# A change to a kernel

A Trainium2 kernel in raw Bass. Each change is traced through the code before it is run; then its result is given, and at the end why.

## The inputs

From the reference program:

~~~python
D_MODEL = 1024
BATCH = 1
SEQ = 512
DEPTH = 1
DEC_BATCH = 8
DEC_SEQ = 4
PAST_LEN = 4096
PAGE_SIZE = 128
N_HEADS_M = 4
HEAD_DIM_M = 256
D_MLSTM = N_HEADS_M * HEAD_DIM_M
MLSTM_CHUNK = 64
POOL_WINDOWS = (2, 4, 8, 16)
N_POOL_GROUPS = 4
POOL_GROUP_DIM = 128
D_POOL = N_POOL_GROUPS * POOL_GROUP_DIM
POOL_BUF = 15
N_EXPERTS = 16
N_EXPERT_GROUPS = 4
EXPERTS_PER_GROUP = N_EXPERTS // N_EXPERT_GROUPS
TOP_K = 2
D_EXPERT = 512
N_IN = 4 * D_MLSTM + 2 * N_HEADS_M + D_POOL + 2 * D_MODEL
ALPHA = (2 * DEPTH) ** 0.25
BETA = (8 * DEPTH) ** -0.25
LN_EPS = 1e-5
kernel_name = "xlstm_pool_moe_hybrid_step"
_drawn_inputs = setup_inputs
def setup_inputs(seed: int = 0) -> dict:
    key = jax.random.key(seed)
    ks = jax.random.split(key, 24)
    nrm = jax.random.normal
    H, dh = N_HEADS_M, HEAD_DIM_M
    forget_bias = jnp.linspace(3.0, 6.0, H)[None, :] + 0.1 * nrm(ks[7], (DEPTH, H))
    input_bias = 0.1 * nrm(ks[8], (DEPTH, H))
    return {
        "x_prompt": nrm(ks[0], (BATCH, SEQ, D_MODEL), jnp.float32),
        "x_sample": nrm(ks[1], (DEC_BATCH, DEC_SEQ, D_MODEL), jnp.float32),
        "state_C": nrm(ks[2], (DEPTH, DEC_BATCH, H, dh, dh), jnp.float32) * dh ** -0.5,
        "state_n": 0.5 * nrm(ks[3], (DEPTH, DEC_BATCH, H, dh), jnp.float32),
        "state_m": 0.5 * nrm(ks[4], (DEPTH, DEC_BATCH, H), jnp.float32),
        "state_pool": nrm(ks[5], (DEPTH, DEC_BATCH, POOL_BUF, D_POOL), jnp.float32),
        "w_in": nrm(ks[6], (DEPTH, D_MODEL, N_IN), jnp.float32) * D_MODEL ** -0.5,
        "b_gate": jnp.concatenate([input_bias, forget_bias], axis=-1).astype(jnp.float32),
        "hn_gain": 1.0 + 0.02 * nrm(ks[9], (DEPTH, H, dh), jnp.float32),
        "w_pool": nrm(ks[10], (DEPTH, N_POOL_GROUPS, POOL_GROUP_DIM, POOL_GROUP_DIM), jnp.float32) * POOL_GROUP_DIM ** -0.5,
        "pool_scale": 1.0 + 0.1 * nrm(ks[11], (DEPTH, D_POOL), jnp.float32),
        "w_proj_a": nrm(ks[12], (DEPTH, D_MLSTM, D_MODEL), jnp.float32) * D_MLSTM ** -0.5,
        "w_proj_b": nrm(ks[13], (DEPTH, D_POOL, D_MODEL), jnp.float32) * D_POOL ** -0.5,
        "w_out": nrm(ks[14], (DEPTH, D_MODEL, D_MODEL), jnp.float32) * (BETA * D_MODEL ** -0.5),
        "ln1_g": 1.0 + 0.02 * nrm(ks[15], (DEPTH, D_MODEL), jnp.float32),
        "ln1_b": 0.02 * nrm(ks[16], (DEPTH, D_MODEL), jnp.float32),
        "ln2_g": 1.0 + 0.02 * nrm(ks[17], (DEPTH, D_MODEL), jnp.float32),
        "ln2_b": 0.02 * nrm(ks[18], (DEPTH, D_MODEL), jnp.float32),
        "w_router": nrm(ks[19], (D_MODEL, N_EXPERTS), jnp.float32) * D_MODEL ** -0.5,
        "b_router": 0.01 * nrm(ks[20], (N_EXPERTS,), jnp.float32),
        "w_e_gate": nrm(ks[21], (DEPTH, N_EXPERTS, D_MODEL, D_EXPERT), jnp.float32) * D_MODEL ** -0.5,
        "w_e_up": nrm(ks[22], (DEPTH, N_EXPERTS, D_MODEL, D_EXPERT), jnp.float32) * D_MODEL ** -0.5,
        "w_e_down": nrm(ks[23], (DEPTH, N_EXPERTS, D_EXPERT, D_MODEL), jnp.float32) * (BETA * D_EXPERT ** -0.5),
    }
def setup_inputs(seed=0):
    import zlib
    import numpy as np
    out = dict(_drawn_inputs(seed))
    spreads = {}
    factors = {}
    for name, (base, spread) in spreads.items():
        noise = np.random.default_rng([zlib.crc32(name.encode()), seed]).standard_normal(out[name].shape)
        drawn = base * np.exp(spread * noise) if base else spread * noise
        out[name] = __import__('jax').numpy.asarray(drawn.astype(out[name].dtype))
    for name, factor in factors.items():
        out[name] = (out[name] * factor).astype(out[name].dtype)
    return out
~~~

## The kernel

This version passes the check below. Parts that the changes do not touch are left out, as marked.

~~~python
from contextlib import ExitStack
import concourse.bass as bass
from concourse import mybir
ALU = mybir.AluOpType
ACT = mybir.ActivationFunctionType
F32 = mybir.dt.float32
F32R = mybir.dt.float32r
BF16 = mybir.dt.bfloat16
I32 = mybir.dt.int32
U32 = mybir.dt.uint32
AX = mybir.AxisListType
P = 128
DM = 1024
SEQ, DB, DT = 512, 8, 4
NS = DB * DT
N = SEQ + NS
PT = SEQ // P
NT = PT + 1
HALF = N // 2
H, DH = 4, 256
NG, GD, BUF = 4, 128, 15
NE, EG, DE = 16, 4, 512
KT = DM // P
VW = DH + 2
ALPHA = 2.0 ** 0.25
EPS = 1e-5
FAR = -1e30
EXT = BUF + SEQ + DB * (BUF + DT)
CAP, QB = 96, 3
XTRA = 12
ROWS = [P] * PT + [NS]
CONST = {}
def _const_columns():
    at = 0
# ... lines 35 to 42 left out
RAW_SLOTS, SPLIT_SLOTS, SET = 3, 3, 6
CHUNK = 2048
# ... lines 45 to 75 left out
class Steps:
    def __init__(self, sem):
        self.sem, self.base, self.count, self.per, self.turn = sem, 0, 0, 0, 0
    def value(self):
        return self.turn * self.per + (self.base + self.count) if self.per else self.base + self.count
    def mark(self, ins):
        ins.then_inc(self.sem, 1)
        self.count += 1
        return self.value()
    def loop(self, turn, per):
        self.base, self.count, self.per, self.turn = self.base + self.count, 0, per, turn
    def end(self, turns):
        assert self.count == self.per, (self.count, self.per)
        self.base, self.count, self.per, self.turn = self.base + self.per * turns, 0, 0, 0
def build(nc, consts, x_prompt, x_sample, state_C, state_n, state_m, state_pool, w_in, b_gate, hn_gain, w_pool,
# ... lines 91 to 95 left out
    def sem(name):
        sems[name] = ctx.enter_context(nc.semaphore(name))
        return sems[name]
    x1_rows = nc.dram_tensor("x1_rows", [N, DM], F32).ap()
    nm_rows = nc.dram_tensor("nm_rows", [H, N], F32).ap()
    kv_rows = nc.dram_tensor("kv_rows", [H, P, KVW], F32).ap()
    y_slots = nc.dram_tensor("y_slots", [(NE + XTRA) * CAP, DM], F32).ap()
# ... lines 103 to 106 left out
    def place(name, shape, dt, offset):
        return nc.alloc_sbuf_tensor_at(name, shape, dt, offset=offset)
# ... lines 109 to 121 left out
    def lay(start, end, *items):
        out = []
        for name, shape, dt in items:
            out.append(place(name, shape, dt, start))
            start += size(shape, dt)
        assert start <= end, (items[-1][0], start - end)
        return out
    cst = keep("cst", [P, CW])
    def const(name, rows=P):
        a, w = CONST[name]
        return cst[0:rows, a:a + w]
# ... lines 133 to 146 left out
    nrows = keep("nrows", [64, P])
# ... lines 148 to 152 left out
    hmv = keep("hmv", [P, NT, 2])
    hve = keep("hve", [P, NT])
    hrs = keep("hrs", [P, NT])
# ... lines 156 to 159 left out
    lst = keep("lst", [P, NT, 2, 6])
# ... lines 161 to 166 left out
    XW = KT * N + 96
    r_xt = region(2 * XW * 4)
    r_ht = region(KT * N * 4)
# ... lines 170 to 173 left out
    XT_END, HT_END = r_xt + 2 * XW * 4, r1
    x_hi, x_lo = lay(r_xt, XT_END, ("x_hi", [P, XW], F32R), ("x_lo", [P, XW], F32R))
# ... lines 176 to 207 left out
    x1, lng, lnb = lay(r_xt, XT_END, ("x1", [P, NT, DM], F32), ("lng", [P, DM], F32), ("lnb", [P, DM], F32))
# ... lines 209 to 211 left out
    assert r_ht + SET * CHUNK * 4 <= r_moe and at_hi + SET * CHUNK * 4 <= at_raw
    at_route = at_raw + 2 * CHUNK * 4
    pairs = place("pairs", [P, NT * EG, 4, 4], F32, at_route)
    x1t = [place(f"x1t{i}", [P, KT, P], F32, at_route + i * DM * 4) for i in range(2)]
# ... lines 216 to 228 stand in the diff
        ("oh2", [P, 2, NT, CAP], BF16), ("diag", [P, NT, P], F32))
    lg, pr, tmp_r, sel, gate, pos = lay(
        r_moe + 9 * DM * 4 + 2 * NT * P * 2, end,
        *[(n, [P, NT, NE], F32) for n in ("lg", "pr", "tmp_r", "sel", "gate", "pos")])
# ... lines 233 to 236 left out
    xg, ys, sets = (xg0, xg1), (ys0, ys1), (set0, set1)
    last_hi = place("last_hi", [P, CHUNK], F32R, at_raw)
    last_lo = place("last_lo", [P, CHUNK], F32R, at_raw + CHUNK * 4)
    ya_rows = place("ya_rows", [P, PT, DM], F32, at_raw)
    ya_last = place("ya_last", [P, DM], F32, at_route)
# ... lines 242 to 247 stand in the diff
    def startup(i):
        b = i if i < PT else 1
        return psum[:, 2 * b:2 * b + 2, :]
    def summed(i):
        return psum[:, 2 * (i % PT):2 * (i % PT) + 2, :]
    def narrow(j):
        return psum[:, 4 + j % 2, :]
    def halves(j):
        return wide(j)[:, :, 0:HALF]
    def gate_up():
# ... lines 258 to 263 stand in the diff
        sem(n) for n in (
            "id_in", "cst_in", "par_in", "gate_in", "wg_in", "nn_in", "spn_in", "wp_in", "x1in", "ln_in", "wr_in"))
    x_in = [sem(f"x_in{i}") for i in range(NT)]
    raw_in = [sem(f"raw_in{i}") for i in range(RAW_SLOTS)]
    set_in = [[sem(f"set{p}_in{i}") for i in range(SET)] for p in range(2)]
    kv_out, ps_done, ps_ok, np_done, np_ok = (sem(n) for n in ("kv_out", "ps_done", "ps_ok", "np_done", "np_ok"))
    kv_in = [sem(f"kv_in{h}") for h in range(H)]
    c_in, c_out, cp_out, outs, m_out, n_out, pool_out = (
        sem(n) for n in ("c_in", "c_out", "cp_out", "outs", "m_out", "n_out", "pool_out"))
    w_hi, w_lo = sem("w_hi"), sem("w_lo")
    z_done, t_done, h_done = sem("z_done"), sem("t_done"), sem("h_done")
    z_free = [sem("z_free0"), sem("z_free1")]
    t_free = [sem("t_free0"), sem("t_free1")]
# ... lines 277 to 281 left out
        sem(n) for n in ("gate_m", "gate_l", "row_ok", "em_ok", "rows_dve"))
    ready = sem("ready")
    diag_ok, e_ok, n_ok, qm_ok, var_ok, rstd_ok, hn_ok, c_upd = (
        sem(n) for n in ("diag_ok", "e_ok", "n_ok", "qm_ok", "var_ok", "rstd_ok", "hn_ok", "c_upd"))
    sv_ok = sem("sv_ok")
    nm_ok, nm_out, bm_in = (sem(n) for n in ("nm_ok", "nm_out", "bm_in"))
    pt_ok, po_ok, pbh_ok, hg_ok, gh_ok, gl_ok, = (
        sem(n) for n in ("pt_ok", "po_ok", "pbh_ok", "hg_ok", "gh_ok",
                         "gl_ok", ))
    mt2_ok, mix_ok, mxh_ok, mxl_ok = (
        sem(n) for n in ("mt2_ok", "mix_ok", "mxh_ok", "mxl_ok"))
    lv_ok, lr_ok, x1_out, x1_ok = (sem(n) for n in ("lv_ok", "lr_ok", "x1_out", "x1_ok"))
    tq_done, xh_ok, xq_done, xq_ok = (sem(n) for n in ("tq_done", "xh_ok", "xq_done", "xq_ok"))
    sh_ok, se_ok, sel_ok, slot_ok, oh_ok, ix_done, idx_ok, xa_ok, bf_ok = (
        sem(n) for n in ("sh_ok", "se_ok", "sel_ok", "slot_ok", "oh_ok", "ix_done", "idx_ok", "xa_ok", "bf_ok"))
    xt_done, xt_ok, gu_done, dn_done, sig_ok, hs_ok, hi_done, ht_ok, ya_ok, yd_ok, y_out = (
        sem(n) for n in ("xt_done", "xt_ok", "gu_done", "dn_done", "sig_ok", "hs_ok", "hi_done", "ht_ok", "ya_ok",
                         "yd_ok", "y_out"))
# ... lines 300 to 306 stand in the diff
    dg_ok, xa2_ok, pc_ok, pf_ok = (sem(n) for n in ("dg_ok", "xa2_ok", "pc_ok", "pf_ok"))
    v2_ok, r2_ok, n2_ok, bias_out = (sem(n) for n in ("v2_ok", "r2_ok", "n2_ok", "bias_out"))
    def z_room(eng, j):
# ... lines 310 to 362 left out
    def dense_split_lo(eng, c):
        eng.wait_ge(w_hi, c + 1)
        slot = c % SPLIT_SLOTS
# ... lines 366 to 375 left out
    PB_AT = [0, 512, 896, 1152]
    block = ctx.enter_context(nc.Block())
    @block.sync
    def _(sp):
        def load_chunk(c, src, k=KT):
# ... lines 381 to 383 left out
            dst = raw[:, s, :].rearrange("p (k n) -> p k n", k=k)
# ... lines 385 to 436 left out
        for h in range(H):
# ... lines 438 to 449 left out
                load_state(h + 1)
            if h == 1:
                for i in range(PT):
# ... lines 453 to 458 stand in the diff
        store_sample_state(H - 1)
        w_b = w_proj_b[0].rearrange("(k p) n -> p k n", p=P)
        w_a = w_proj_a[0].rearrange("(k p) n -> p k n", p=P)
        load_chunk(C_PB, w_b[:, :, 0:512], k=4)
        t_evacuated(sp, T_NOUT)
        for dt in range(2):
            sp.dma_start(n_sample[0][:, :, dt * P:(dt + 1) * P].rearrange("b h d -> (b h) d"),
                         nrows[32 * dt:32 + 32 * dt, :]).then_inc(n_out, 16)
# ... lines 467 to 471 left out
        for t in range(1, 4):
            c = C_MIX + 3 * (t - 1)
            load_chunk(c, win(g0 + 256 * t))
            load_chunk(c + 1, win(g0 + DM + 256 * t))
            load_chunk(c + 2, w_a[:, :, 256 * t:256 * t + 256])
        w_o = w_out[0].rearrange("(k p) n -> p k n", p=P)
        for j in range(4):
# ... lines 479 to 485 stand in the diff
        sp.dma_start(lng[:], ln1_g[0].partition_broadcast(P)).then_inc(ln_in, 16)
        sp.dma_start(lnb[:], ln1_b[0].partition_broadcast(P)).then_inc(ln_in, 16)
        def load_gate_up(e, p, half):
            for n, wt in enumerate((w_e_gate, w_e_up)):
# ... lines 490 to 495 left out
        def reload_gate_up(e, p, used):
            for half in range(2):
                sp.wait_ge(gu_done, used + half)
# ... lines 499 to 505 left out
        for half in range(2):
            load_gate_up(0, 0, half)
        for half in range(2):
# ... lines 509 to 518 left out
        for half in range(2):
            load_gate_up(1, 1, half)
        for half in range(2):
# ... lines 522 to 526 left out
        sp.dma_start(lng[:], ln2_g[0].partition_broadcast(P)).then_inc(ln_in, 16)
        reload_gate_up(3, 1, 3)
        reload_down(2, 0, 1)
        with sp.Fori(2, NE // 2) as t:
            reload_gate_up(2 * t, 0, 4 * t - 3)
            reload_down(2 * t - 1, 1, 4 * t - 5)
# ... lines 533 to 556 stand in the diff
        sp.wait_ge(c_out, 32 * H)
        sp.wait_ge(cp_out, 16 * H)
    @block.gpsimd
    def _(pl):
        minus_half = const("half")
# ... lines 562 to 568 left out
        pl.wait_ge(cst_in, 16)
# ... lines 570 to 575 left out
        with nc.allow_non_contiguous_dma(reason="small parameters"):
            pl.dma_start(gain[:], hn_gain[0].rearrange("h (c p) -> p (h c)", p=P)).then_inc(par_in, 16)
            pl.dma_start(pscale[:], pool_scale[0].rearrange("(g p) -> p g", p=P)).then_inc(par_in, 16)
            pl.dma_start(brt[:], b_router.partition_broadcast(P)).then_inc(par_in, 16)
            pl.dma_start(wr[:], w_router.rearrange("(k p) n -> p k n", p=P)).then_inc(wr_in, 16)
        pl.wait_ge(ready, H)
# ... lines 582 to 588 stand in the diff
        for t in range(4):
            for c in range(2):
                z_evacuated(pl, Z["M", t, 2 + c])
                z_evacuated(pl, Z["PB", 2 * t + c])
                nc.gpsimd.tensor_tensor(sg[2 + c][:], sg[2 + c][:], yb[:, 2 * t + c, :], ALU.mult).then_inc(mt2_ok, 1)
        for n, i in enumerate(ROW_ORDER):
            r = ROWS[i]
            pl.wait_ge(lv_ok, n + 1)
            nc.gpsimd.tensor_tensor(hrs[0:r, i:i + 1], hve[0:r, i:i + 1], minus_half[0:r, 0:1],
                                    ALU.pow).then_inc(lr_ok, 1)
        def hold():
            nc.gpsimd.tensor_tensor(held[:], minus_half[0:1, 0:1], minus_half[0:1, 0:1], ALU.add
                                    ).then_inc(held_ok, 1)
        def gather(e):
            idx = bass.IndirectOffsetOnAxis(ap=idx_i[0:CAP, e:e + 1].bitcast(U32), axis=0)
            pl.indirect_dma_start(xg[e % 2][0:CAP], None, x1_rows, idx).then_inc(g_in[e % 2], 16)
        def store_y(e):
# ... lines 606 to 612 stand in the diff
        gather(0)
        pl.wait_ge(idx_ok, 2)
        gather(1)
        pl.wait_ge(y_out, 16 * (XTRA // 4))
        for e in range(2, NE):
            if e in OH_FIRST:
                pl.wait_ge(idx_ok, OH_FIRST.index(e) + 1)
            pl.wait_ge(xt_done, e - 1)
# ... lines 621 to 654 stand in the diff
        def inverse_root(i):
            r = ROWS[i]
            pl.wait_ge(v2_ok, i + 1)
            nc.gpsimd.tensor_tensor(hrs[0:r, i:i + 1], hve[0:r, i:i + 1], minus_half[0:r, 0:1],
                                    ALU.pow).then_inc(r2_ok, 1)
        inverse_root(0)
        for i in range(NT):
            r = ROWS[i]
            if i < NT - 1:
                inverse_root(i + 1)
# ... lines 665 to 670 stand in the diff
        def two(t):
            return t.rearrange("p (a n) -> p a n", a=2)
        for i in range(NT):
            r = ROWS[i]
# ... lines 675 to 695 left out
        def key(h, c):
# ... lines 697 to 699 left out
            nc.scalar.activation(kt[:, c, N:].rearrange("p (g n) -> p g n", g=3),
                                 halves(j)[:, 1, SEQ - HALF:].unsqueeze(1).to_broadcast([P, 3, NS]), ACT.Copy,
                                 scale=DH ** -0.5).then_inc(z_free[j % 2], 1)
# ... lines 703 to 737 left out
        def heads_out(h):
            for c in range(2):
                j = Z["S", h, c]
                ac.wait_ge(z_done, j + 1)
                dst, scale = ht[:, 2 * h + c, :], ch[h % 2][:, 15 + c:16 + c]
# ... lines 743 to 871 left out
        def prompt_states_out(first, end_):
            for g in range(first, end_):
                src, dst = prompt_state(g)
# ... lines 875 to 883 left out
        def gate_sigmoid(done):
            ac.wait_ge(gu_done, done)
            nc.scalar.activation(gs[:], gate_up()[:, :, 0, :], ACT.Sigmoid).then_inc(sig_ok, 1)
        def store_half(e, done):
            ac.wait_ge(dn_done, done)
            nc.scalar.copy(ys[e % 2][0:CAP, 0:512], psum[0:CAP, 4, :]).then_inc(ya_ok, 1)
# ... lines 890 to 902 left out
        for i in range(NT):
            r = ROWS[i]
            nc.scalar.mul(x1[0:r, i, :], x1[0:r, i, :], ALPHA).then_inc(xal_ok, 1)
        def turn(e, odd, last=False, y_used=None):
            gate_sigmoid(2 * e + 2)
            if not last:
                columns(e + 2)
            if y_used is not None:
                ac.wait_ge(*y_used)
            store_half(0 if odd else 1, 2 * e)
            hidden_columns(e + 1)
        turn(1, True)
        turn(2, False)
# ... lines 916 to 924 stand in the diff
                columns(j + (NE + 1))
                gate_sigmoid(2 * j + (2 * NE + 2))
                hidden_columns(j + (NE + 1))
# ... lines 928 to 942 stand in the diff
        st = Steps(dve)
        def step(ins):
            ve_.wait_ge(dve, st.mark(ins))
# ... lines 946 to 953 left out
        for i in range(NT):
            r = ROWS[i]
            ve_.wait_ge(x_hi_ok, i + 1)
            dst = lambda t: t[:, 0:KT * N].rearrange("p (k t) -> p k t", k=KT)[:, :, i * P:i * P + r]
# ... lines 958 to 1229 left out
        def mix(t):
# ... lines 1231 to 1239 left out
            for c in range(2):
                ve_.wait_ge(mxh_ok, 2 * t + c + 1)
                at = slice((2 * t + c) * N, (2 * t + c + 1) * N)
# ... lines 1243 to 1251 left out
        v.tensor_copy(before_b[:], const("before"))
        v.tensor_copy(ones_b[:], const("ones"))
        v.tensor_copy(tok_bf[:], const("tokid"))
        v.tensor_scalar(const("slot"), const("slot"), 1.0, None, ALU.add)
# ... lines 1256 to 1270 left out
        def last_rows(i):
            j = Z["T", i]
            rest = wide(j).rearrange("p b n -> p (b n)")
# ... lines 1274 to 1352 left out
                last = v.tensor_tensor(onehot[:, i, e0:e1], bc(const("slot")[:, 0:CAP], 1, [P, e1 - e0, CAP]),
                                       bc(tmp_r[:, i, e0:e1], 2, [P, e1 - e0, CAP]), ALU.is_equal)
# ... lines 1355 to 1358 left out
        def rows_of(g):
            e0, e1 = OH_FIRST[g], OH_FIRST[g + 1]
            ve_.wait_ge(ix_done, g + 1)
            found = psum[0:CAP, 7, 0:96 * (e1 - e0)].rearrange("p (e c) -> p e c", c=96)[:, :, 0:2]
# ... lines 1363 to 1377 left out
        def choice_gates():
# ... lines 1379 to 1382 left out
            step(choice(s1[:], s1[:], sel[:], ALU.mult))
            step(choice(lg[:], gate[:], s1[:], ALU.mult))
            step(v.tensor_reduce(gates_ab[:, 0, :], lg[:], AX.X, ALU.add))
# ... lines 1386 to 1391 stand in the diff
                step(v.scalar_tensor_tensor(ovf[:], cnt_v[:], float(CAP * k), ovf[:], ALU.is_gt, ALU.add))
            step(v.tensor_tensor_scan(incl[:], ovf[:], zero16[:], 0.0, ALU.add, ALU.add))
            step(v.tensor_tensor(obase[:], incl[:], ovf[:], ALU.subtract))
            step(v.tensor_tensor(obase[:], obase[:], const("expert"), ALU.subtract))
            step(v.tensor_scalar(obase[:], obase[:], 15.0, None, ALU.add))
        def result_rows():
# ... lines 1398 to 1409 left out
            v.tensor_copy(ctl[:], cnt_v[:, 0:XTRA + 1]).then_inc(xa_ok, 1)
        def silu(done):
            ve_.wait_ge(sig_ok, done + 1)
            ve_.wait_ge(dve, st.mark(v.tensor_tensor(gs[:], gate_up()[:, :, 0, :], gs[:], ALU.mult)))
            v.tensor_tensor(hs[:], gate_up()[:, :, 1, :], gs[:], ALU.mult).then_inc(hs_ok, 1)
        def store_half(e, done):
            ve_.wait_ge(dn_done, done)
            v.tensor_copy(ys[e % 2][0:CAP, 512:768], psum[0:CAP, 5, 0:256])
            for b in range(QB):
                last = v.tensor_copy(ys[e % 2][b * 32:b * 32 + 32, 768:DM], fourth_columns(b))
# ... lines 1420 to 1425 stand in the diff
                ve_.wait_ge(*y_used)
            store_half(0 if odd else 1, 2 * e)
        rows_of(2)
# ... lines 1429 to 1431 left out
        turn(2, False)
        rows_of(4)
        result_rows()
# ... lines 1435 to 1448 stand in the diff
                st.loop(j, 5)
                bx = rsx[:, 0:1]
                step(v.tensor_copy(bx, const("block")[:, bass.ds(j, 1)]))
# ... lines 1452 to 1454 left out
                    last = v.tensor_tensor(oh2[:, a], bc(const("slot")[:, 0:CAP], 1, [P, NT, CAP]),
                                           bc(dx[:, a, :], 2, [P, NT, CAP]), ALU.is_equal)
                last.then_inc(oh2_ok, 1)
                ve_.wait_ge(ix2_done, j + 1)
                step(v.tensor_copy(idx_f[0:CAP, 0:2], psum[0:CAP, 7, 0:2]))
                v.scalar_tensor_tensor(idx_c[0:CAP], idx_f[0:CAP, 1:2], float(P), idx_f[0:CAP, 0:1], ALU.mult, ALU.add
                                       ).then_inc(ix2_ok, 1)
# ... lines 1462 to 1496 stand in the diff
        ident = const("ident")
        def chunk(c, k, a, n, kk=KT):
            slot, w = c % SPLIT_SLOTS, CHUNK // kk
            at = slice(k * w + a, k * w + a + n)
# ... lines 1501 to 1524 left out
        def half(j, a, c, col_, rhs_hi, rhs_lo, kk=KT, ks=None):
# ... lines 1526 to 1562 left out
        head_sel = const("head_sel", H)
        for h in range(H):
            at = 3 * h * (NS + DB)
# ... lines 1566 to 1583 left out
        def keys_in(h, q):
# ... lines 1585 to 1588 left out
            for i in range(2 * q, min(2 * q + 2, NT)):
                for c in range(2):
                    at = (i % 2) * DH + c * P
# ... lines 1592 to 1604 left out
        def rows_out(h, t):
# ... lines 1606 to 1608 left out
            for i in range(t + 1):
                at = PB_AT[i] + (t - i) * P
# ... lines 1611 to 1638 left out
        def beside(h, n, a):
            if h < H - 1:
                unit, c, at = Z["QK"[n // 2], h + 1, n % 2], 3 * h + 3 + n // 2, (n % 2) * P
            else:
                unit, c, at = gate_unit(n)
            half(unit, a, c, at, x_hi, x_lo)
        for h in range(H):
# ... lines 1646 to 1671 left out
            for b in range(DB):
# ... lines 1673 to 1676 left out
                else:
                    unit, c, at = gate_unit(4 + b // 4)
# ... lines 1679 to 1835 left out
        mm(out[:, NE:NT * NE], before_b[:], chosen[:, NE:NT * NE], start=False, stop=True).then_inc(t_done, 1)
        def rows_of(g):
            pe.wait_ge(oh_ok, g + 1)
            if g:
                pe.wait_ge(idx_ok, g)
# ... lines 1841 to 1849 stand in the diff
        prompt_states(12, 19)
        rows_of(1)
        prompt_states(19, 6 * PT)
# ... lines 1853 to 1858 left out
        def up(p, loaded, half):
            for s in (2 * half, 2 * half + 1):
                pe.wait_ge(set_in[p][s], loaded)
            for k in range(4):
                kk = 4 * half + k
                for j in range(QB):
                    for b in range(QB + 1):
                        mine, at = (b, j) if b < QB else (j, QB)
                        w = sets[p][:, 2 * half:2 * half + 2, k * DE + at * P:k * DE + at * P + P]
# ... lines 1868 to 1874 stand in the diff
                for j in range(QB):
                    for b in range(QB + 1):
                        mine, at = (b, j) if b < QB else (j, QB)
                        h_ = hT[:, kk, 32 * mine:32 * mine + 32] if kk < QB else hT[:, mine, CAP:P]
                        w = sets[p][:, 4 + half, k * DM + 256 * at:k * DM + 256 * at + 256]
                        last = mm(results()[32 * b:32 * b + 32, 256 * j:256 * j + 256], h_, w,
                                  start=kk == 0 and j != 1, stop=kk == QB and j > 0)
            last.then_inc(dn_done, 1)
        def hidden_in():
            for j in range(QB):
                last = nc.tensor.transpose(psum[:, 6, j * P:(j + 1) * P], hs[:, j, :], ident)
            last.then_inc(hi_done, 1)
        pe.wait_ge(g_in[0], 16)
# ... lines 1888 to 1905 left out
        def turn(e, odd, loaded, down_loaded, next_rows, first=False):
            p = 1 if odd else 0
            pe.wait_ge(xt_ok, e + 1)
            for half in range(2):
                up(p, loaded, half)
            if next_rows is not None:
                pe.wait_ge(*next_rows)
                rows_in(0 if odd else 1)
            if first:
                pe.wait_ge(np_ok, 1)
            else:
                pe.wait_ge(yd_ok, e - 1)
                pe.wait_ge(ya_ok, e - 1)
            pe.wait_ge(ht_ok, e)
            for half in range(2):
                down(1 - p, down_loaded, half)
            pe.wait_ge(hs_ok, e + 1)
            hidden_in()
        turn(1, True, 16, 16, (g_in[0], 32), first=True)
# ... lines 1925 to 1927 left out
        turn(3, True, 32, 32, (g_in[0], 48))
        rows_of(5)
        with pe.Fori(2, NE // 2 - 1) as t:
# ... lines 1931 to 1942 stand in the diff
                pe.wait_ge(oh2_ok, j + 1)
                for a in range(2):
                    for i in range(NT):
# ... lines 1946 to 1948 left out
                pe.wait_ge(g_in[0], 16 * j + 16 * (NE // 2 + 1))
                rows_in(0)
                pe.wait_ge(xt_ok, j + (NE + 1))
                for half in range(2):
                    up(0, 16 * j + 16 * (NE // 2 + 1), half)
                pe.wait_ge(hs_ok, j + (NE + 1))
                hidden_in()
                pe.wait_ge(ht_ok, j + (NE + 1))
                pe.wait_ge(yd_ok, j + NE)
                pe.wait_ge(ya_ok, j + NE)
                for half in range(2):
# ... lines 1960 to 1989 stand in the diff
_OUTS = [(1, SEQ, DM), (DB, DT, DM), (1, 1, H, DH, DH), (1, 1, H, DH), (1, 1, H), (1, 1, BUF, NG * GD),
         (1, DB, H, DH, DH), (1, DB, H, DH), (1, DB, H), (1, DB, BUF, NG * GD)]
def _constants():
# ... lines 1993 to 2031 left out
~~~

## The check

Each version is built for the chip and then run in the instruction-level simulator with its race detector on. The run must end, and the outputs must be finite and agree with the reference within bounds. A version can fail by a data race, a semaphore race, a deadlock, NaN or inf, wrong values, a read of memory that it has not written, or a refusal by the build. The simulator fills memory that was never written with NaN and refuses most reads of bytes that still belong to an earlier tile.

## Change 1, to the kernel above

~~~diff
--- before.py
+++ after.py
@@ -216,13 +216,15 @@
     onehot = place("onehot", [P, NT, NE, CAP], BF16, at_raw)
     s1, selb = lay(at_route + DM * 4, at_route + CHUNK * 4, ("s1", [P, NT, NE], F32), ("selb", [P, NT, NE], BF16))
     assert NT * NE * CAP * 2 <= 2 * CHUNK * 4
-    rsm, rk, before_b, ones_b, gates_ab, dest_f, dx, cnt_v, ovf, incl, obase, zero16, idx_f, ovx, tok_bf, dest_i, idx_i, idx_c, ctl = lay(
+    rsm, rk, before_b, ones_b, gates_ab, dest_f, dx, cnt_v, ovf, incl, obase, zero16, idx_f, ovx, tok_bf, dest_i, idx_i, idx_c, ctl, oh14, named, tok_at, tok_f, gslot, rest = lay(
         after_ln, XT_END, ("rsm", [P, 6, NT * EG], F32), ("rk", [P, NT, NE], F32),
         ("before_b", [P, P], BF16), ("ones_b", [P, P], BF16), ("gates_ab", [P, 2, NT], F32), ("dest_f", [P, 2, NT], F32),
         ("dx", [P, 2, NT], F32), ("cnt_v", [P, NE], F32), ("ovf", [P, NE], F32), ("incl", [P, NE], F32),
         ("obase", [P, NE], F32), ("zero16", [P, NE], F32), ("idx_f", [P, 2 * NE], F32), ("ovx", [P, XTRA, NE], F32),
         ("tok_bf", [P, NT * 2], BF16), ("dest_i", [P, 2, NT], I32), ("idx_i", [P, NE], I32), ("idx_c", [P, 1], I32),
-        ("ctl", [P, XTRA + 1], I32))
+        ("ctl", [P, XTRA + 1], I32),
+        ("oh14", [P, N], F32), ("named", [P, NT, 3, 5], BF16), ("tok_at", [P, 2, NT], F32), ("tok_f", [P, 2], F32),
+        ("gslot", [P, 2], F32), ("rest", [P, NT, 2], F32))
     xg0, xg1, xt, gs, hs, hT, ys0, ys1, oh2, diag = lay(
         r_moe, end, ("xg0", [P, DM], F32), ("xg1", [P, DM], F32), ("xt", [P, KT, CAP], F32), ("gs", [P, QB, P], F32),
         ("hs", [P, QB, P], F32), ("hT", [P, QB, P], F32), ("ys0", [P, DM], F32), ("ys1", [P, DM], F32),
@@ -242,6 +244,9 @@
     ya = [ya_rows[:, i, :] for i in range(PT)] + [ya_last[:]]
     (ybk,) = lay(r_ht, r_moe, ("ybk", [P, NT, DM], F32))
     yb_ = [ybk[:, i, :] for i in range(NT)]
+    hT_last = place("hT_last", [P, QB, P], F32, r_ht + NT * DM * 4)
+    oh15 = place("oh15", [P, N], F32, at_route + DM * 4)
+    late = (oh14, oh15)
     psum = ctx.enter_context(nc.psum_tensor("psum", [P, 8, 512], F32))
     def wide(j):
         return psum[:, 2 * (j % 2):2 * (j % 2) + 2, :]
@@ -258,6 +263,8 @@
         return psum[:, 2:4, :].rearrange("p b n -> p (b n)")[:, 0:QB * 2 * P].rearrange("p (j q n) -> p j q n", j=QB, q=2)
     def results():
         return psum[:, 4:6, :].rearrange("p b n -> p (b n)")[:, 0:QB * 256]
+    def results_last():
+        return psum[:, 6:8, :].rearrange("p b n -> p (b n)")[:, 0:QB * 256]
     def fourth_columns(b):
         return results()[CAP:P, 256 * b:256 * b + 256]
     id_in, cst_in, par_in, gate_in, wg_in, nn_in, spn_in, wp_in, x1in, ln_in, wr_in = (
@@ -300,7 +307,8 @@
     g_in = [sem("g_in0"), sem("g_in1")]
     ys_out = [sem("ys_out0"), sem("ys_out1")]
     oh2_ok, ix2_done, ix2_ok, held_ok = (sem(n) for n in ("oh2_ok", "ix2_done", "ix2_ok", "held_ok"))
-    y15_out, last_out = sem("y15_out"), sem("last_out")
+    zero_out, ov_in = sem("zero_out"), sem("ov_in")
+    ROWS_AT = (5, 6, 7, 8, 10)
     ya_in = [sem(f"ya_in{i}") for i in range(NT)]
     yb_in = [sem(f"yb_in{i}") for i in range(NT)]
     xal_ok, dve_tail = sem("xal_ok"), sem("dve_tail")
@@ -453,6 +461,11 @@
                     sp.dma_start(y_prompt[0, i * P:(i + 1) * P, :], ln2_b[0].partition_broadcast(P)).then_inc(bias_out, 16)
                 sp.dma_start(y_sample.rearrange("b t d -> (b t) d"), ln2_b[0].partition_broadcast(NS)
                              ).then_inc(bias_out, 16)
+                sp.wait_ge(cst_in, 16)
+                for e in (NE - 2, NE - 1):
+                    for c in (0, 512):
+                        sp.dma_start(y_slots[e * CAP:(e + 1) * CAP, c:c + 512], const("head_sel")[32:32 + CAP, 0:512]
+                                     ).then_inc(zero_out, 16)
         sp.wait_ge(t_done, T_HEAD + 4 * T_PER_HEAD - 1)
         sp.dma_start(spn[:], state_pool[0].rearrange("b j c -> (b j) c")).then_inc(spn_in, 16)
         sp.dma_start(wp[:], w_pool[0].rearrange("g c e -> c g e")).then_inc(wp_in, 16)
@@ -479,7 +492,7 @@
             load_chunk(C_WO + j, w_o[:, :, 256 * j:256 * j + 256])
         sp.wait_ge(z_done, J_WO)
         sp.wait_ge(y_out, 16 * (XTRA // 4))
-        sp.wait_ge(y15_out, 16)
+        sp.wait_ge(zero_out, 64)
         for i in range(PT):
             sp.dma_start(x1[:, i, :], x_prompt[0, i * P:(i + 1) * P, :]).then_inc(x1in, 16)
         sp.dma_start(x1[0:NS, PT, :], x_sample.rearrange("b t d -> (b t) d")).then_inc(x1in, 16)
@@ -533,24 +546,22 @@
             reload_gate_up(2 * t + 1, 1, 4 * t - 1)
             reload_down(2 * t, 0, 4 * t - 3)
         reload_down(NE - 1, 1, 2 * NE - 5)
-        sp.wait_ge(ya_ok, NE)
-        sp.dma_start(y_slots[(NE - 1) * CAP:NE * CAP, 0:512], ys[1][0:CAP, 0:512]).then_inc(last_out, 16)
-        sp.wait_ge(yd_ok, NE)
-        sp.dma_start(y_slots[(NE - 1) * CAP:NE * CAP, 512:DM], ys[1][0:CAP, 512:DM]).then_inc(last_out, 16)
+        sp.wait_ge(np_ok, 1)
+        n_halves = n_prompt[0, 0].rearrange("h (t p) -> (h t) p", p=P)
+        for k in range(2):
+            sp.dma_start(n_halves[6 * k:6 + 2 * k, :], nrows[32 * k:32 * k + 6 - 4 * k, :]).then_inc(n_out, 16)
+        sp.wait_ge(outs, 16 * NT)
+        sp.wait_ge(cp_out, 16 * H)
         sp.wait_ge(xa_ok, 1)
         extra = sp.value_load(ctl[0:1, XTRA:XTRA + 1], min_val=0, max_val=XTRA)
         with sp.If(extra > 0):
+            sp.dma_start(lnb[:], ln2_b[0].partition_broadcast(P)).then_inc(ln_in, 16)
             with sp.Fori(0, XTRA) as j:
                 e = sp.value_load(ctl[0:1, bass.ds(j, 1)], min_val=0, max_val=NE - 1)
                 reload_gate_up(e, 0, 2 * j + (2 * NE - 1))
                 reload_down(e, 0, 2 * j + (2 * NE - 1))
             sp.nop()
         sp.nop()
-        sp.wait_ge(np_ok, 1)
-        n_halves = n_prompt[0, 0].rearrange("h (t p) -> (h t) p", p=P)
-        for k in range(2):
-            sp.dma_start(n_halves[6 * k:6 + 2 * k, :], nrows[32 * k:32 * k + 6 - 4 * k, :]).then_inc(n_out, 16)
-        sp.wait_ge(outs, 16 * NT)
         sp.wait_ge(pool_out, 32)
         sp.wait_ge(n_out, 64)
         sp.wait_ge(m_out, 32)
@@ -582,7 +593,6 @@
         for b in range(0, XTRA, 4):
             pl.dma_start(y_slots[(NE + b) * CAP:(NE + b + 4) * CAP, :].rearrange("(b p) d -> p b d", p=CAP),
                          x_hi[0:CAP, 0:4 * DM].bitcast(F32).rearrange("p (b d) -> p b d", b=4)).then_inc(y_out, 16)
-        pl.dma_start(y_slots[(NE - 1) * CAP:NE * CAP, :], x_hi[0:CAP, 0:DM].bitcast(F32)).then_inc(y15_out, 16)
         for h in range(H):
             pl.wait_ge(var_ok, h + 1)
             nc.gpsimd.tensor_tensor(hrs[:], hve[:], minus_half, ALU.pow).then_inc(rstd_ok, 1)
@@ -606,7 +616,7 @@
             pl.wait_ge(ya_ok, e + 1)
             pl.wait_ge(yd_ok, e + 1)
             pl.dma_start(y_slots[e * CAP:(e + 1) * CAP, :], ys[e % 2][0:CAP]).then_inc(ys_out[e % 2], 16)
-        pl.wait_ge(y15_out, 16)
+        pl.wait_ge(zero_out, 64)
         pl.wait_ge(idx_ok, 1)
         pl.wait_ge(x1_out, 16 * NT)
         pl.wait_ge(ps_done, 2)
@@ -621,34 +631,17 @@
             gather(e)
             if e >= 4:
                 store_y(e - 4)
-        for e in range(NE - 4, NE - 1):
+        for e in range(NE - 4, NE - 2):
             store_y(e)
-        hold()
-        extra = pl.value_load(ctl[0:1, XTRA:XTRA + 1], min_val=0, max_val=XTRA)
-        with pl.If(extra > 0):
-            with pl.Fori(0, XTRA) as j:
-                pl.wait_ge(ix2_ok, j + 1)
-                pl.wait_ge(held_ok, j + 1)
-                hold()
-                idx = bass.IndirectOffsetOnAxis(ap=idx_c[0:CAP].bitcast(U32), axis=0)
-                pl.indirect_dma_start(xg[0][0:CAP], None, x1_rows, idx).then_inc(g_in[0], 16)
-                pl.wait_ge(ya_ok, j + (NE + 1))
-                pl.wait_ge(yd_ok, j + (NE + 1))
-                pl.wait_ge(ys_out[0], 16 * NE // 2)
-                pl.dma_start(y_slots[bass.ds((j + NE) * CAP, CAP), :], ys[0][0:CAP]).then_inc(y_out, 16)
-                pl.wait_ge(y_out, 16 * j + 16 * (XTRA // 4 + 1))
-            pl.nop()
-        pl.nop()
         def gather_rows(a, buf, i):
             r = ROWS[i]
             idx = bass.IndirectOffsetOnAxis(ap=dest_i[0:r, a, i:i + 1].bitcast(U32), axis=0)
             pl.indirect_dma_start(buf[i][0:r], None, y_slots, idx).then_inc((ya_in, yb_in)[a][i], 16)
-        pl.wait_ge(ys_out[0], 16 * NE // 2)
+        pl.wait_ge(ys_out[0], 16 * (NE // 2 - 1))
         pl.wait_ge(ys_out[1], 16 * (NE // 2 - 1))
-        pl.wait_ge(dn_done, 2 * NE - 2)
         for i in range(NT):
             gather_rows(0, ya, i)
-        pl.wait_ge(last_out, 32)
+        pl.wait_ge(gu_done, 2 * NE - 2)
         for i in range(NT):
             gather_rows(1, yb_, i)
         pl.wait_ge(bias_out, 16 * NT)
@@ -665,6 +658,39 @@
             pl.wait_ge(n2_ok, i + 1)
             dst = y_prompt[0, i * P:(i + 1) * P, :] if i < PT else y_sample.rearrange("b t d -> (b t) d")
             pl.dma_start(dst, x1[0:r, i, :], accum_op=ALU.add).then_inc(outs, 16)
+        hold()
+        extra = pl.value_load(ctl[0:1, XTRA:XTRA + 1], min_val=0, max_val=XTRA)
+        with pl.If(extra > 0):
+            pl.wait_ge(outs, 16 * NT)
+            for e in (NE - 2, NE - 1):
+                store_y(e)
+            pl.wait_ge(ys_out[0], 16 * NE // 2)
+            pl.wait_ge(ys_out[1], 16 * NE // 2)
+            with pl.Fori(0, XTRA) as j:
+                pl.wait_ge(ix2_ok, j + 1)
+                pl.wait_ge(held_ok, j + 1)
+                hold()
+                idx = bass.IndirectOffsetOnAxis(ap=idx_c[0:CAP].bitcast(U32), axis=0)
+                pl.indirect_dma_start(xg[0][0:CAP], None, x1_rows, idx).then_inc(g_in[0], 16)
+                pl.wait_ge(ya_ok, j + (NE + 1))
+                pl.wait_ge(yd_ok, j + (NE + 1))
+                pl.dma_start(y_slots[bass.ds((j + NE) * CAP, CAP), :], ys[0][0:CAP]).then_inc(y_out, 16)
+                pl.wait_ge(y_out, 16 * j + 16 * (XTRA // 4 + 1))
+            for i in range(NT):
+                r = ROWS[i]
+                pl.dma_start(xg[1][0:r], x1_rows[i * P:i * P + r, :]).then_inc(ov_in, 16)
+                for a in range(2):
+                    idx = bass.IndirectOffsetOnAxis(ap=dest_i[0:r, a, i:i + 1].bitcast(U32), axis=0)
+                    pl.indirect_dma_start(ya[a][0:r], None, y_slots, idx).then_inc(ov_in, 16)
+                pl.wait_ge(v2_ok, NT + i + 1)
+                nc.gpsimd.tensor_tensor(hrs[0:r, i:i + 1], hve[0:r, i:i + 1], minus_half[0:r, 0:1],
+                                        ALU.pow).then_inc(r2_ok, 1)
+                pl.wait_ge(n2_ok, NT + i + 1)
+                dst = y_prompt[0, i * P:(i + 1) * P, :] if i < PT else y_sample.rearrange("b t d -> (b t) d")
+                pl.dma_start(dst, xg[1][0:r]).then_inc(outs, 16)
+                pl.wait_ge(outs, 16 * (NT + i) + 16)
+            pl.nop()
+        pl.nop()
     @block.scalar
     def _(ac):
         st = Steps(act)
@@ -916,9 +942,23 @@
         with ac.Fori(1, NE // 2 - 1) as t:
             turn(2 * t + 1, True, y_used=(ys_out[0], 16 * t))
             turn(2 * t + 2, False, y_used=(ys_out[1], 16 * t))
-        turn(NE - 1, True, True, y_used=(ys_out[0], 16 * (NE // 2 - 1)))
+        gate_sigmoid(2 * NE)
+        ac.wait_ge(hi_done, NE)
+        nc.scalar.copy(hT_last[:], psum[:, 6, 0:QB * P].rearrange("p (q t) -> p q t", q=QB)).then_inc(ht_ok, 1)
+        ac.wait_ge(ys_out[0], 16 * (NE // 2 - 1))
+        store_half(0, 2 * NE - 2)
+        nc.scalar.copy(ys[0][0:CAP, 512:768], psum[0:CAP, 5, 0:256])
+        for b in range(QB):
+            last = nc.scalar.copy(ys[0][b * 32:b * 32 + 32, 768:DM], fourth_columns(b))
+        last.then_inc(yd_ok, 1)
         ac.wait_ge(ys_out[1], 16 * (NE // 2 - 1))
-        store_half(1, 2 * NE)
+        ac.wait_ge(dn_done, 2 * NE)
+        nc.scalar.copy(ys[1][0:CAP, 0:768], results_last()[0:CAP, 0:768]).then_inc(ya_ok, 1)
+        for i in range(NT):
+            r = ROWS[i]
+            ac.wait_ge(pf_ok, i + 1)
+            ac.wait_ge(r2_ok, i + 1)
+            nc.scalar.activation(x1[0:r, i, :], x1[0:r, i, :], ACT.Copy, scale=hrs[0:r, i:i + 1]).then_inc(n2_ok, 1)
         extra = ac.value_load(ctl[0:1, XTRA:XTRA + 1], min_val=0, max_val=XTRA)
         with ac.If(extra > 0):
             with ac.Fori(0, XTRA) as j:
@@ -928,15 +968,6 @@
                 store_half(0, 2 * j + (2 * NE + 2))
             ac.nop()
         ac.nop()
-        for i in range(NT):
-            r = ROWS[i]
-            nc.scalar.activation(diag[0:r, i, 0:r], const("ident", r)[:, 0:r], ACT.Copy, scale=gates_ab[0:r, 1, i:i + 1]
-                                 ).then_inc(dg_ok, 1)
-        for i in range(NT):
-            r = ROWS[i]
-            ac.wait_ge(pf_ok, i + 1)
-            ac.wait_ge(r2_ok, i + 1)
-            nc.scalar.activation(x1[0:r, i, :], x1[0:r, i, :], ACT.Copy, scale=hrs[0:r, i:i + 1]).then_inc(n2_ok, 1)
     @block.vector
     def _(ve_):
         v = nc.vector
@@ -1386,6 +1417,17 @@
             step(choice(rk[:], sel[:], s1[:], ALU.subtract))
             step(choice(lg[:], gate[:], rk[:], ALU.mult))
             step(v.tensor_reduce(gates_ab[:, 1, :], lg[:], AX.X, ALU.add))
+            part = lambda k: named[:, :, 1:3, 2 + k:3 + k].rearrange("p i e o -> p i (e o)")
+            v.memset(named[:, :, 0, 2:5], 0.0)
+            numbers = const("tokid").rearrange("p (i q) -> p i q", q=2)
+            for e in range(3):
+                last = v.tensor_copy(named[:, :, e, 0:2], numbers)
+            step(last)
+            step(v.tensor_copy(part(0), gate[:, :, NE - 2:NE]))
+            step(v.tensor_tensor(rest[:], gate[:, :, NE - 2:NE], part(0), ALU.subtract))
+            step(v.tensor_copy(part(1), rest[:]))
+            step(v.tensor_tensor(rest[:], rest[:], part(1), ALU.subtract))
+            step(v.tensor_copy(part(2), rest[:]))
         def extra_blocks():
             step(v.tensor_scalar(ovf[:], cnt_v[:], float(CAP), None, ALU.is_gt))
             for k in range(2, -(-N // CAP)):
@@ -1420,6 +1462,20 @@
             last.then_inc(yd_ok, 1)
         silu(0)
         choice_gates()
+        def late_slots():
+            found = psum[0:CAP, 7, 96:3 * 96].rearrange("p (e c) -> p e c", c=96)[:, :, 2:5]
+            step(v.tensor_reduce(gslot[0:CAP], found, AX.X, ALU.add))
+            step(v.tensor_copy(tok_f[0:CAP], idx_i[0:CAP, NE - 2:NE]))
+            for i in range(NT):
+                last = v.tensor_scalar(tok_at[0:CAP, :, i:i + 1].rearrange("p e o -> p (e o)"), tok_f[0:CAP],
+                                       float(1 - P * i), None, ALU.add)
+            step(last)
+            for q, oh in enumerate(late):
+                for i in range(NT):
+                    r = ROWS[i]
+                    last = v.tensor_scalar(oh[0:CAP, P * i:P * i + r], const("slot", CAP)[:, 0:r], tok_at[0:CAP, q, i:i + 1],
+                                           gslot[0:CAP, q:q + 1], ALU.is_equal, ALU.mult)
+            step(last)
         def turn(e, odd, y_used=None):
             silu(e)
             if y_used is not None:
@@ -1435,14 +1491,63 @@
         turn(3, True, y_used=(ys_out[0], 16))
         rows_of(5)
         turn(4, False, y_used=(ys_out[1], 16))
+        ve_.wait_ge(idx_ok, 6)
+        late_slots()
         with ve_.Fori(2, NE // 2 - 1) as t:
             st.loop(t - 2, 2)
             turn(2 * t + 1, True, y_used=(ys_out[0], 16 * t))
             turn(2 * t + 2, False, y_used=(ys_out[1], 16 * t))
             st.end(NE // 2 - 3)
-        turn(NE - 1, True, y_used=(ys_out[0], 16 * (NE // 2 - 1)))
+        tail = Steps(dve_tail)
+        def step2(ins):
+            ve_.wait_ge(dve_tail, tail.mark(ins))
+        def add_first(i):
+            r = ROWS[i]
+            ve_.wait_ge(xal_ok, i + 1)
+            ve_.wait_ge(ya_in[i], 16)
+            v.scalar_tensor_tensor(x1[0:r, i, :], ya[i][0:r], gates_ab[0:r, 0, i:i + 1], x1[0:r, i, :], ALU.mult, ALU.add
+                                   ).then_inc(xa2_ok, 1)
+        def add_second(i):
+            r = ROWS[i]
+            ve_.wait_ge(xa2_ok, i + 1 if i < PT else ROWS_AT[PT] - 1)
+            ve_.wait_ge(yb_in[i], 16)
+            v.scalar_tensor_tensor(x1[0:r, i, :], yb_[i][0:r], gates_ab[0:r, 1, i:i + 1], x1[0:r, i, :], ALU.mult, ALU.add
+                                   ).then_inc(xa2_ok, 1)
+        silu(NE - 1)
+        for i in range(2):
+            add_first(i)
+        add_first(2)
+        add_first(3)
+        add_second(0)
         ve_.wait_ge(ys_out[1], 16 * (NE // 2 - 1))
-        store_half(1, 2 * NE)
+        ve_.wait_ge(dn_done, 2 * NE)
+        for b in range(QB):
+            last = v.tensor_copy(ys[1][b * 32:b * 32 + 32, 768:DM], results_last()[CAP:P, 256 * b:256 * b + 256])
+        last.then_inc(yd_ok, 1)
+        add_second(1)
+        ve_.wait_ge(ln_in, 48)
+        def stats(i):
+            r = ROWS[i]
+            ve_.wait_ge(pc_ok, i + 1)
+            for q in range(2):
+                last = v.bn_stats(lst[0:r, i, q, :], summed(i)[0:r, q, :])
+            step2(last)
+            step2(v.bn_aggr(hmv[0:r, i, :], lst[0:r, i].rearrange("p q s -> p (q s)")))
+            v.tensor_scalar(hve[0:r, i:i + 1], hmv[0:r, i, 1:2], EPS, None, ALU.add).then_inc(v2_ok, 1)
+        def centred(i):
+            r = ROWS[i]
+            v.scalar_tensor_tensor(x1[0:r, i, :], summed(i)[0:r].rearrange("p b n -> p (b n)"), hmv[0:r, i, 0:1],
+                                   lng[0:r, :], ALU.subtract, ALU.mult).then_inc(pf_ok, 1)
+        stats(0)
+        for i in range(NT):
+            centred(i)
+            if i < 2:
+                add_second(i + 2)
+            if i == 2:
+                add_first(PT)
+                add_second(PT)
+            if i < NT - 1:
+                stats(i + 1)
         extra = ve_.value_load(ctl[0:1, XTRA:XTRA + 1], min_val=0, max_val=XTRA)
         with ve_.If(extra > 0):
             with ve_.Fori(0, XTRA) as j:
@@ -1462,35 +1567,23 @@
                 silu(j + NE)
                 store_half(0, 2 * j + (2 * NE + 2))
                 st.end(XTRA)
+            ve_.wait_ge(ln_in, 64)
+            for i in range(NT):
+                r, acc = ROWS[i], xg[1][0:ROWS[i]]
+                ve_.wait_ge(ov_in, 48 * i + 48)
+                step(v.tensor_scalar(acc, acc, ALPHA, None, ALU.mult))
+                for a in range(2):
+                    step(v.scalar_tensor_tensor(acc, ya[a][0:r], gates_ab[0:r, a, i:i + 1], acc, ALU.mult, ALU.add))
+                for b in range(2):
+                    last = v.bn_stats(lst[0:r, i, b, :], acc[:, 512 * b:512 * b + 512])
+                step(last)
+                step(v.bn_aggr(hmv[0:r, i, :], lst[0:r, i].rearrange("p q s -> p (q s)")))
+                v.tensor_scalar(hve[0:r, i:i + 1], hmv[0:r, i, 1:2], EPS, None, ALU.add).then_inc(v2_ok, 1)
+                step(v.scalar_tensor_tensor(acc, acc, hmv[0:r, i, 0:1], lng[0:r], ALU.subtract, ALU.mult))
+                ve_.wait_ge(r2_ok, NT + i + 1)
+                v.scalar_tensor_tensor(acc, acc, hrs[0:r, i:i + 1], lnb[0:r], ALU.mult, ALU.add).then_inc(n2_ok, 1)
             ve_.nop()
         ve_.nop()
-        tail = Steps(dve_tail)
-        def step2(ins):
-            ve_.wait_ge(dve_tail, tail.mark(ins))
-        for i in range(NT):
-            r = ROWS[i]
-            ve_.wait_ge(xal_ok, i + 1)
-            ve_.wait_ge(ya_in[i], 16)
-            v.scalar_tensor_tensor(x1[0:r, i, :], ya[i][0:r], gates_ab[0:r, 0, i:i + 1], x1[0:r, i, :], ALU.mult, ALU.add
-                                   ).then_inc(xa2_ok, 1)
-        ve_.wait_ge(ln_in, 48)
-        def stats(i):
-            r = ROWS[i]
-            ve_.wait_ge(pc_ok, i + 1)
-            for q in range(2):
-                last = v.bn_stats(lst[0:r, i, q, :], summed(i)[0:r, q, :])
-            step2(last)
-            step2(v.bn_aggr(hmv[0:r, i, :], lst[0:r, i].rearrange("p q s -> p (q s)")))
-            v.tensor_scalar(hve[0:r, i:i + 1], hmv[0:r, i, 1:2], EPS, None, ALU.add).then_inc(v2_ok, 1)
-        def centred(i):
-            r = ROWS[i]
-            v.scalar_tensor_tensor(x1[0:r, i, :], summed(i)[0:r].rearrange("p b n -> p (b n)"), hmv[0:r, i, 0:1],
-                                   lng[0:r, :], ALU.subtract, ALU.mult).then_inc(pf_ok, 1)
-        stats(0)
-        for i in range(NT):
-            centred(i)
-            if i < NT - 1:
-                stats(i + 1)
     @block.tensor
     def _(pe):
         mm = nc.tensor.matmul
@@ -1841,9 +1934,14 @@
             for e in range(OH_FIRST[g], OH_FIRST[g + 1]):
                 for i in range(NT):
                     at = 96 * (e - OH_FIRST[g])
-                    last = mm(psum[0:CAP, 7, at:at + 96].rearrange("p (a q) -> p a q", a=48), onehot[:, i, e, :],
-                              tok_bf[:, 2 * i:2 * i + 2].unsqueeze(1).to_broadcast([P, 48, 2]),
-                              start=i == 0, stop=i == NT - 1)
+                    if e < NE - 3:
+                        last = mm(psum[0:CAP, 7, at:at + 96].rearrange("p (a q) -> p a q", a=48), onehot[:, i, e, :],
+                                  tok_bf[:, 2 * i:2 * i + 2].unsqueeze(1).to_broadcast([P, 48, 2]),
+                                  start=i == 0, stop=i == NT - 1)
+                    else:
+                        last = mm(psum[0:CAP, 7, at:at + 95].rearrange("p (a q) -> p a q", a=19), onehot[:, i, e, :],
+                                  named[:, i, e - (NE - 3), :].unsqueeze(1).to_broadcast([P, 19, 5]),
+                                  start=i == 0, stop=i == NT - 1)
             last.then_inc(ix_done, 1)
         prompt_states(8, 12)
         rows_of(0)
@@ -1868,7 +1966,7 @@
                         last = mm(gate_up()[32 * b:32 * b + 32, j], xt[:, kk, 32 * mine:32 * mine + 32], w,
                                   start=kk == 0 and j != 1, stop=kk == KT - 1 and j > 0)
             last.then_inc(gu_done, 1)
-        def down(p, loaded, half):
+        def down(p, loaded, half, hT=hT, results=results):
             pe.wait_ge(set_in[p][4 + half], loaded)
             for k in range(2):
                 kk = 2 * half + k
@@ -1931,12 +2029,44 @@
             turn(2 * t, False, 16 * t + 16, 16 * t, (g_in[1], 16 * t + 16))
             turn(2 * t + 1, True, 16 * t + 16, 16 * t + 16, (g_in[0], 16 * t + 32))
         turn(NE - 2, False, 8 * NE, 8 * NE - 16, (g_in[1], 8 * NE))
-        turn(NE - 1, True, 8 * NE, 8 * NE, None)
+        pe.wait_ge(xt_ok, NE)
+        for half in range(2):
+            up(1, 8 * NE, half)
+        pe.wait_ge(yd_ok, NE - 2)
+        pe.wait_ge(ya_ok, NE - 2)
+        pe.wait_ge(ht_ok, NE - 1)
+        down(0, 8 * NE, 0)
+        pe.wait_ge(hs_ok, NE)
+        hidden_in()
+        down(0, 8 * NE, 1)
         pe.wait_ge(ht_ok, NE)
-        pe.wait_ge(yd_ok, NE - 1)
-        pe.wait_ge(ya_ok, NE - 1)
         for half in range(2):
-            down(1, 8 * NE, half)
+            down(1, 8 * NE, half, hT_last, results_last)
+        def own_rows(i, first=True):
+            r = ROWS[i]
+            pe.wait_ge(xa2_ok, ROWS_AT[i])
+            if i >= PT:
+                pe.wait_ge(pf_ok, i - PT + 1)
+            for b in range(2):
+                mm(summed(i)[0:r, b, :], ident[0:r, 0:r], x1[0:r, i, b * 512:b * 512 + 512], start=first, stop=False)
+        def add_late(i, q, first=False):
+            r = ROWS[i]
+            pe.wait_ge(ya_ok, NE - 1 + q)
+            pe.wait_ge(yd_ok, NE - 1 + q)
+            for b in range(2):
+                last = mm(summed(i)[0:r, b, :], late[q][0:CAP, P * i:P * i + r], ys[q][0:CAP, b * 512:b * 512 + 512],
+                          start=first, stop=q == 1)
+            if q:
+                last.then_inc(pc_ok, 1)
+        for i in range(2):
+            add_late(i, 0, True)
+        for i in range(2):
+            own_rows(i, False)
+            add_late(i, 1)
+        for i in range(2, NT):
+            own_rows(i)
+            add_late(i, 0)
+            add_late(i, 1)
         extra = pe.value_load(ctl[0:1, XTRA:XTRA + 1], min_val=0, max_val=XTRA)
         with pe.If(extra > 0):
             with pe.Fori(0, XTRA) as j:
@@ -1960,30 +2090,6 @@
                     down(0, 16 * j + 16 * (NE // 2 + 1), half)
             pe.nop()
         pe.nop()
-        def sum_start(i):
-            r = ROWS[i]
-            pe.wait_ge(xa2_ok, i + 1)
-            if i >= PT:
-                pe.wait_ge(pf_ok, i - PT + 1)
-            for q in range(2):
-                mm(summed(i)[0:r, q, :], ident[0:r, 0:r], x1[0:r, i, q * 512:q * 512 + 512], start=True, stop=False)
-        def sum_end(i):
-            r = ROWS[i]
-            pe.wait_ge(dg_ok, i + 1)
-            pe.wait_ge(yb_in[i], 16)
-            for q in range(2):
-                last = mm(summed(i)[0:r, q, :], diag[0:r, i, 0:r], yb_[i][0:r, q * 512:q * 512 + 512], start=False,
-                          stop=True)
-            last.then_inc(pc_ok, 1)
-        pe.wait_ge(dg_ok, 1)
-        for i in range(PT - 1):
-            sum_start(i)
-        sum_end(0)
-        sum_start(PT - 1)
-        for i in range(1, PT):
-            sum_end(i)
-        sum_start(PT)
-        sum_end(PT)
 _INS = ["x_prompt", "x_sample", "state_C", "state_n", "state_m", "state_pool", "w_in", "b_gate", "hn_gain", "w_pool",
         "pool_scale", "w_proj_a", "w_proj_b", "w_out", "ln1_g", "ln1_b", "ln2_g", "ln2_b", "w_router", "b_router",
         "w_e_gate", "w_e_up", "w_e_down"]
~~~

### Trace

1. Hunks in order.
- Layout: adds `oh14`, `named`, `tok_at`, `tok_f`, `gslot`, `rest` after `ctl`. `hT_last` goes at `r_ht + NT*DM*4`, `oh15` at `at_route + DM*4`, and `results_last` on banks 6 and 7.
- Semaphores: `zero_out` and `ov_in` replace `y15_out` and `last_out`; `ROWS_AT` is added.
- SP: zeroes `y_slots` of experts 14 and 15; the tail is reordered and `lnb` is loaded on overflow.
- Pool: stores stop at expert 13, gather waits change, and the overflow path moves last and recomputes rows.
- ScalarE: expert 14's whole result is copied to `ys[0]`, and columns 0:768 of expert 15 to `ys[1]`. It increments `ya_ok` and `yd_ok`.
- VectorE: builds `named` and the late matrices, adds gathered rows, and stores the last quarter of expert 15.
- TensorE: five-column index products, a reordered tail, and `own_rows`/`add_late` in banks `2*(i%4)`.

2. Space after the layer-norm rows. The region is 2*4448*4 = 35584 bytes; `x1`, `lng` and `lnb` take 28672, leaving 6912 if `after_ln` follows them directly. The old items total 2828. The new ones are 2176+150+40+8+8+40 = 2422. The sum is 5250, and rounding 25 items to 32 bytes adds at most 775. It fits. `named` is 150 bytes, so alignment of `tok_at` rests on `size`, which is left out.

3. Does `hT_last` or `ybk` overwrite live weights? Set 0 starts at `r_ht` with 8192-byte slots. `ybk` covers bytes 0 to 20480, and `hT_last` covers 20480 to 22016, all in gate/up slots 0 to 2. Expert 14's `up` ends at `gu_done` 30. The second gathers wait `pl.wait_ge(gu_done, 2 * NE - 2)`, which is 30. `hT_last` waits for `hi_done` 16, later on TensorE. The down weights are in slots 4 and 5. This closes.

4. Index products. Columns 96:288 require experts 13, 14, 15 in group 5; `OH_FIRST` is left out. Each product writes 19*5 = 95 columns, and the read takes offsets 2:5. `named` is finished in `choice_gates` before `silu(1)`, while TensorE reaches group 5 after `turn(3)` and its `hs_ok` 4. Three bf16 parts sum to the gate. An empty slot gives gate 0, so its row is zero. `const("slot")` was raised by 1, matching `float(1 - P * i)`.

5. Are the late matrices ready? `late_slots` ends with `step(last)`, long before `silu(15)`, and TensorE waits `hs_ok` 16 before `add_late`. `oh15` overlays `s1` and `x1t[1]`, whose printed use is earlier. The widths of `slot` and `head_sel` are left out.

6. Banks in the tail. Expert 15's transposes use bank 6; ScalarE copies them, then TensorE passes `pe.wait_ge(ht_ok, NE)` before writing banks 6 and 7. In the final evacuation ScalarE reads partitions 0:96 and VectorE 96:128. The Trainium skill's PSUM page permits simultaneous accesses to different quadrants of a bank. `add_late` for i=0,1 uses banks 0 to 3, after `xt_ok` 16 and `hs_ok` 16. Banks 4 to 7 are rewritten only after `ya_ok` 16 and `yd_ok` 16. Row 4 reuses banks 0 and 1 after `pf_ok` 1. No collision appears.

7. The `xa2_ok` counts. First additions 0..3 give 1..4; second additions 0, 1, 2, 3 give 5, 6, 7, 8; row 4 gives 9 and 10. `ROWS_AT` is (5,6,7,8,10), and row 4's second addition waits 9. Trip i=0 emits `centred(0)`, `add_second(2)`, `stats(1)`; the last needs row 1 only at 6. Trip i=2 emits both row 4 additions before `stats(3)`. No cycle.

8. The `ya_ok` and `yd_ok` counts. `turn(14)` stores expert 13 and leaves both at 14. ScalarE then does `store_half(0, 2 * NE - 2)`, giving `ya_ok` 15. After four further copies, `last.then_inc(yd_ok, 1)` is meant as `yd_ok` 15. VectorE, after `ve_.wait_ge(dn_done, 2 * NE)`, copies expert 15's quarter and also does `last.then_inc(yd_ok, 1)`, meant as 16. Until now the printed main-path increments of `yd_ok` came from VectorE. Does something order ScalarE's increment before VectorE's?

9. Trace of VectorE's prerequisites. `silu(15)` needs `sig_ok` 16, which ScalarE emits before its expert 14 stores. The first additions need gathers, issued after `ys_out` 112 on both semaphores, meaning experts through 13. `add_second(0)` needs `gu_done` 30 and a gather. `ys_out[1]` 112 is expert 13. `dn_done` 32 needs TensorE's last `down`.

10. Trace of that `down`. TensorE passes `ya_ok`/`yd_ok` 14, `ht_ok` 15, `hs_ok` 16, then `ht_ok` 16. ScalarE emits `ht_ok` 16 at the `hT_last` copy, before it waits for `ys_out[0]` and starts `store_half(0, ...)`. The last `down` writes banks 6 and 7, so it has no wait on the evacuation of banks 4 and 5. It can reach `dn_done` 32 while ScalarE is anywhere in its expert 14 copies. No edge from ScalarE's fifteenth `yd_ok` increment reaches VectorE.

11. The consuming wait. `add_late(0, 0, True)` waits `ya_ok` 15 and `yd_ok` 15, then reads all columns of `ys[0]`. Count `yd_ok` from 14. ScalarE's first copy gives `ya_ok` 15. If VectorE increments next, `yd_ok` is 15 and TensorE proceeds while ScalarE still writes columns 512:1024. If ScalarE increments first, the same wait is met by the right producer. Does `ya_ok` cover this? No: it is raised before the 512:768 and 768:DM copies. The wait at 16 needs both increments, but it follows the first read.

12. How likely is the wrong order in time? ScalarE can begin when `dn_done` is 30, and VectorE must await two more halves plus additions, so usual timing favours ScalarE. That is duration, not an ordering edge. The previous code kept engine halves separate and had one producer of `yd_ok` at this point.

13. Remaining places. `zero_out` reaches 64 from four transfers and both waits ask for 64. The overflow path stores experts 14 and 15 after all `outs`, and waits both `ys_out` at 128. `ln_in` reaches 64 only after SP has waited `outs` 80, which follows the waits at 48. `ov_in` adds 48 per trip, and the pool waits for `outs` before the next trip. No earlier fault appears.

14. Weighing. Layout, banks, weight overlays and row sums close on the printed lines. The open place is `yd_ok`: two engines increment it without mutual order, and TensorE's wait for 15 can be met by either. The underlying overlap on `ys[0]` would be a data race on the unfavourable schedule, but the semaphore ambiguity exists on every schedule and in the usual timing is met first. The forecast is a semaphore race; a pass remains possible if the detector judges only the order that the timing produces.

Verdict before the run: it fails with a semaphore race (chance of passing: 30 in 100).

### Result

The version failed with a semaphore race.

~~~text
SemaphoreRace: DVE (I-2786) increments semaphore 223:yd_ok from 15 to 16 and is not ordered after PE (I-9017)'s wait for it >= 15, which can be met by Activation (I-1433) (incremented it to 15) and also by this update: on hardware the wait may pass after either.
~~~

## Trying a fix

Step 11 found this: PE's I-9017 is `add_late`'s wait for `yd_ok` 15, Activation's I-1433 is the fifteenth increment, and DVE's I-2786 is expert 15's, here 15 to 16. VectorE must wait for count 15 before its increment, which keeps both stores and their engines.

~~~diff
--- before.py
+++ after.py
@@ -1522,4 +1522,5 @@
         ve_.wait_ge(ys_out[1], 16 * (NE // 2 - 1))
         ve_.wait_ge(dn_done, 2 * NE)
+        ve_.wait_ge(yd_ok, NE - 1)
         for b in range(QB):
             last = v.tensor_copy(ys[1][b * 32:b * 32 + 32, 768:DM], results_last()[CAP:P, 256 * b:256 * b + 256])
~~~

VectorE has made only 14 increments, so its new wait for 15 needs ScalarE's, and its own then comes after the increments that TensorE's wait counted. ScalarE's stores need `dn_done` 30 and `ys_out[0]` 112, neither of which depends on the blocked copy, so no cycle appears. No space or count changes. The main risk is a second fault in the reordered tail that this race hid. Chance of passing: 82 in 100.

The patched version passed the check.

The run confirms that the added wait closes the reported pair and that no second fault shows in the simulator; the patched version was not run on a chip. The patch cures the fault, because VectorE can no longer supply the fifteenth increment. It gives up the overlap of VectorE's expert 15 copies, and of `add_second(1)` behind them, with ScalarE's expert 14 copies. No other printed place calls for the same mend.

## Why change 1 failed

For a wait for at least a count, an increment that the wait did not count is safe if it is ordered after the wait, or after the increments that the wait counted. This rule is settled from the tools' source. VectorE's increment had neither order, so the good order that the run took did not clear it. Before the change, VectorE alone raised `yd_ok` on the printed lines of the main path, and its own program order kept the counts apart.

On a chip, the Trainium skill's architecture page says engines run in parallel and synchronise only through semaphores. In the bad order TensorE could read `ys[0]` while ScalarE still writes 512:DM, since `ya_ok` is raised after 0:512 only. The harm is possible, depends on timing, and was not run on a chip.

The trace in hindsight. Steps 8, 10 and 11 hold and decided it: two producers, no edge from ScalarE's copies to the last `down`, and a wait that either producer can meet.

The result settles step 14's doubt about whether the detector judges only the order that timing produces: it reported the pair although the increments came in the good order.

Step 2's alignment, step 3's start of set 0, step 4's `OH_FIRST` and step 5's `slot` and `head_sel` widths rested on left-out lines. The patched version's pass supports them in the simulator only.

To carry over. When a change gives a counting semaphore a second producing engine, check for each intermediate value that a wait uses whether the later producer is ordered behind that wait or behind the earlier one's increment. A chain through a third engine helps only if it starts after one of these.
